# A change to a kernel

A Trainium2 kernel in raw Bass. Each change is traced through the code before it is run; then its result is given, and at the end why.

## The inputs

From the reference program:

~~~python
D_MODEL = 1024
BATCH = 1
SEQ = 1024
DEPTH = 2
HEAD_DIM = 64
N_HEADS = D_MODEL // HEAD_DIM
N_HEADS_A = N_HEADS // 2
N_HEADS_B = N_HEADS - N_HEADS_A
N_HEADS_C = N_HEADS
IDX_HEADS = 16
IDX_DIM = 64
TOPK_MAX = 256
DIL_PATTERNS = ((128, 1), (512, 4), (2048, 16))
Q_BLOCK = 128
D_FF = 2816
CONV_WIDTH = 3
P_DIM = 256
ROPE_THETA = 10000.0
EPS = 1e-6
N_EVEN = (DEPTH + 1) // 2
N_ODD = DEPTH // 2
EVEN_SPLITS = (N_HEADS_A * HEAD_DIM,) * 3 + (N_HEADS_A,) + (N_HEADS_B * HEAD_DIM,) * 3 + (IDX_HEADS * IDX_DIM, IDX_DIM, IDX_HEADS)
WIN_EVEN = int(sum(EVEN_SPLITS))
WIN_ODD = 3 * N_HEADS_C * HEAD_DIM
kernel_name = "fox_dsa_dilated_hybrid_trunk"
_drawn_inputs = setup_inputs
def setup_inputs(seed: int = 0) -> dict:
    key = jax.random.key(seed)
    ks = jax.random.split(key, 24)
    f32 = jnp.float32
    nrm = lambda k, shape, sc: jax.random.normal(k, shape, f32) * sc
    gain = lambda k, shape: 1.0 + 0.05 * jax.random.normal(k, shape, f32)
    return {
        "x": nrm(ks[0], (BATCH, SEQ, D_MODEL), 1.0),
        "p": nrm(ks[1], (DEPTH, BATCH, SEQ, P_DIM), 1.0),
        "norm_mix": gain(ks[2], (DEPTH, D_MODEL)),
        "w_in_even": nrm(ks[3], (N_EVEN, D_MODEL, WIN_EVEN), D_MODEL ** -0.5),
        "b_forget": 3.0 + 0.5 * jax.random.normal(ks[4], (N_EVEN, N_HEADS_A), f32),
        "q_norm_a": gain(ks[5], (N_EVEN, HEAD_DIM)),
        "k_norm_a": gain(ks[6], (N_EVEN, HEAD_DIM)),
        "q_norm_b": gain(ks[7], (N_EVEN, HEAD_DIM)),
        "k_norm_b": gain(ks[8], (N_EVEN, HEAD_DIM)),
        "w_in_odd": nrm(ks[9], (N_ODD, D_MODEL, WIN_ODD), D_MODEL ** -0.5),
        "q_norm_c": gain(ks[10], (N_ODD, HEAD_DIM)),
        "k_norm_c": gain(ks[11], (N_ODD, HEAD_DIM)),
        "w_out": nrm(ks[12], (DEPTH, D_MODEL, D_MODEL), 0.5 * D_MODEL ** -0.5),
        "norm_ffn": gain(ks[13], (DEPTH, D_MODEL)),
        "w_gate": nrm(ks[14], (DEPTH, D_MODEL, D_FF), D_MODEL ** -0.5),
        "w_up": nrm(ks[15], (DEPTH, D_MODEL, D_FF), D_MODEL ** -0.5),
        "conv_w": nrm(ks[16], (DEPTH, CONV_WIDTH, D_FF), CONV_WIDTH ** -0.5),
        "conv_b": nrm(ks[17], (DEPTH, D_FF), 0.02),
        "w_down": nrm(ks[18], (DEPTH, D_FF, D_MODEL), 0.5 * D_FF ** -0.5),
        "norm_ple": gain(ks[19], (DEPTH, D_MODEL)),
        "w_ple_gate": nrm(ks[20], (DEPTH, D_MODEL, D_MODEL), D_MODEL ** -0.5),
        "w_ple_proj": nrm(ks[21], (DEPTH, P_DIM, D_MODEL), 0.5 * P_DIM ** -0.5),
    }
def setup_inputs(seed=0):
    import zlib
    import numpy as np
    out = dict(_drawn_inputs(seed))
    spreads = {}
    factors = {'norm_mix': 4.154,
     'q_norm_a': 8.0,
     'k_norm_a': 8.0,
     'q_norm_b': 8.0,
     'k_norm_b': 8.0,
     'q_norm_c': 8.0,
     'k_norm_c': 8.0,
     'conv_b': 6.852,
     'norm_ple': 8.0}
    for name, (base, spread) in spreads.items():
        noise = np.random.default_rng([zlib.crc32(name.encode()), seed]).standard_normal(out[name].shape)
        drawn = base * np.exp(spread * noise) if base else spread * noise
        out[name] = __import__('jax').numpy.asarray(drawn.astype(out[name].dtype))
    for name, factor in factors.items():
        out[name] = (out[name] * factor).astype(out[name].dtype)
    return out
~~~

## The kernel

This version passes the check below. Parts that the changes do not touch are left out, as marked.

~~~python
from contextlib import ExitStack
import numpy as np
import concourse.bass as bass
from concourse import mybir
ALU = mybir.AluOpType
ACT = mybir.ActivationFunctionType
AX_X = mybir.AxisListType.X
F32 = mybir.dt.float32
F32R = mybir.dt.float32r
BF16 = mybir.dt.bfloat16
I32 = mybir.dt.int32
P = 128
D = 1024
SEQ = 1024
NT = SEQ // P
KD = D // P
HD = 64
FF = 2816
NFB = FF // P
PD = 256
IDXH = 16
TOPK = 256
TSEL = TOPK // P
EPS = 1e-6
NEG = -1e30
# ... lines 26 to 35 left out
    half = HD // 2
# ... lines 37 to 41 left out
    causal = np.where(dist >= 0, 0.0, NEG).astype(np.float32)
    mult = np.zeros(dist.shape)
# ... lines 44 to 46 left out
    fold = np.concatenate([np.tile(np.eye(HD), (2, 1)), np.zeros((P, HD))], 1)
    square = np.stack([np.eye(P), np.triu(np.ones((P, P))), np.ones((P, P)), fold]).astype(np.float32)
    bits = np.broadcast_to((1 << np.arange(30, -1, -1)).astype(np.int32), (P, 31))
    seen = (np.arange(P)[:, None] + P * np.arange(TSEL, NT)[None, :] + 1).astype(np.float32)
# ... lines 51 to 65 left out
    def sb(self, name, shape, dt=F32):
        return self.ctx.enter_context(self.nc.sbuf_tensor(f"{self.name}_{name}", shape, dt))
    def ps(self, name, shape, dt=F32):
        return self.ctx.enter_context(self.nc.psum_tensor(f"{self.name}_{name}", shape, dt))
    def sem(self, name):
        self.used.append(self.nc.alloc_semaphore(f"{self.name}_{name}"))
        return self.used[-1]
# ... lines 73 to 78 left out
def transpose_stage(nc, name, src, hi, lo, ident, kb, gain=None):
# ... lines 80 to 83 left out
    with Stage(nc, name) as st:
# ... lines 85 to 88 left out
        half = st.sb("half", [P, NT])
# ... lines 90 to 92 left out
        xn_ready, turned, hi_done, lo_done = (st.sem(n) for n in ("xn_ready", "turned", "hi_done", "lo_done"))
        block = st.block()
        def bank(t, h):
            return nbank * (t % 2) + h
        if gain is not None:
            @block.sync
            def _(sp):
# ... lines 100 to 102 left out
            def _(pool):
# ... lines 104 to 108 left out
        def _(act):
# ... lines 110 to 120 left out
        def _(dve):
# ... lines 122 to 135 left out
            for t in range(NT):
                if t + 1 < NT:
                    make(t + 1)
                for h in range(nbank):
                    dve.wait_ge(hi_done, nbank * t + h + 1)
                    dst = (slice(None), slice(h * nb, (h + 1) * nb), slice(t * P, (t + 1) * P))
# ... lines 142 to 144 left out
        def _(pe):
            for t in range(NT):
                pe.wait_ge(xn_ready, t + 1)
                for h in range(nbank):
                    if t >= 2:
                        pe.wait_ge(lo_done, nbank * (t - 2) + h + 1)
                    for k in range(nb):
                        col = (h * nb + k) * P
                        mm = pe.transpose(tp[:, bank(t, h), k * P:(k + 1) * P], xn[:, t % 2, col:col + P], ident)
                    mm.then_inc(turned, 1)
def dense_stage(nc, name, hi, lo, pieces, strip_w, chunks=2, store=None, resid=None, stats=None,
# ... lines 156 to 159 left out
    NB = 4
    stat_strips = len(rstd_strips)
    with Stage(nc, name) as st:
# ... lines 163 to 171 left out
        copied, squared, summed, rest_done = (st.sem(n) for n in ("copied", "squared", "summed", "rest_done"))
        stored = [st.sem(f"stored{b}") for b in range(2)]
        half = st.sb("half", [P, NT, strip_w // HD]) if stats is not None else None
# ... lines 175 to 184 left out
        def _(sp):
# ... lines 186 to 226 left out
        def _(act):
# ... lines 228 to 233 left out
            def body(s, b, w, w_next):
                if w_next:
                    split(s + 1, 1 - b, w_next)
                if store is not None:
                    for t in range(NT):
                        act.wait_ge(filled, NT * s + t + 1)
                        if not isinstance(s, int) or NT * s + t >= 2:
                            act.wait_ge(stored[t % 2], (s * (NT // 2) + (t // 2 + 1)) * 16)
                        if isinstance(s, int) and s in value_strips:
                            act.activation(vout[:, t % 2, :, 0, :], acc[:, t % NB, 0:w].rearrange("p (h d) -> p h d", d=HD),
                                           ACT.Copy).then_inc(copied, 1)
                            act.wait_ge(rest_done, NT * value_strips.index(s) + t + 1)
                            act.sem_inc(bank_free, 1)
                            continue
                        if stats is not None:
                            seen = NT * s + (t + 1) if not isinstance(s, int) else min(NT * s + t + 1, NT * stat_strips + 2)
                            act.wait_ge(squared, seen)
                        act.activation(out[:, t % 2, 0:w], acc[:, t % NB, 0:w], ACT.Copy).then_inc(copied, 1)
                        act.wait_ge(copied, NT * s + t + 1)
                        act.sem_inc(bank_free, 1)
            split(0, 0, widths[0])
            strips(act, body)
        @block.vector
        def _(dve):
            def split(s, b, w):
                for c in range(chunks):
                    dve.wait_ge(hi_ready, chunks * s + c + 1)
                    part = (slice(None), b, slice(c * kc, (c + 1) * kc), slice(0, w))
                    dve.tensor_tensor(w_lo[part], raw[:, c % 2, :, 0:w], w_hi[part].bitcast(F32), ALU.subtract).then_inc(lo_ready, 1)
            def body(s, b, w, w_next):
                if w_next:
                    split(s + 1, 1 - b, w_next)
                for t in range(NT):
                    if resid is not None:
                        dve.wait_ge(filled, NT * s + t + 1)
                        cols = resid[:, t, bass.ds(s * strip_w, w)]
                        dve.tensor_tensor(cols, acc[:, t % NB, 0:w], cols, ALU.add).then_inc(bank_free, 1)
                    if isinstance(s, int) and s in value_strips:
                        dve.wait_ge(copied, NT * s + t + 1)
                        dve.tensor_tensor(vout[:, t % 2, :, 1, :], acc[:, t % NB, 0:w].rearrange("p (h d) -> p h d", d=HD),
                                          vout[:, t % 2, :, 0, :].bitcast(F32), ALU.subtract).then_inc(rest_done, 1)
                    if stats is not None and (not isinstance(s, int) or s < stat_strips):
                        u = NT * s + t
                        dve.wait_ge(copied, u + 1)
                        dve.wait_ge(summed, u + 1)
                        dve.tensor_tensor(sq[:, 0:w], out[:, t % 2, 0:w], out[:, t % 2, 0:w], ALU.mult).then_inc(squared, 1)
                        dve.wait_ge(squared, u + 3)
                        g = w // HD
                        dve.tensor_reduce(stats[:, t, bass.ds(s * (strip_w // HD), g)],
                                          sq[:, 0:g * HD].rearrange("p (g d) -> p g d", d=HD), AX_X, ALU.add).then_inc(summed, 1)
            if stats is not None:
                dve.sem_inc(squared, 2)
                dve.sem_inc(summed, 1)
            split(0, 0, widths[0])
            strips(dve, body)
        if stats is not None:
            @block.gpsimd
            def _(pool):
                g = strip_w // HD
                pool.memset(half[:], -0.5).then_inc(rstd_step, 1)
                for n, s in enumerate(rstd_strips):
                    part = stats[:, :, s * g:(s + 1) * g]
                    pool.wait_ge(summed, NT * (s + 1) + 1)
                    pool.tensor_scalar(part, part, 1.0 / HD, EPS, ALU.mult, ALU.add).then_inc(rstd_step, 1)
# ... lines 298 to 301 left out
        def _(pe):
            def body(s, b, w, w_next):
                for t in range(NT):
                    pe.wait_ge(bank_free, NT * s + t + 1)
                    for k in range(KD):
                        if t == 0 and k % kc == 0:
                            pe.wait_ge(lo_ready, chunks * s + k // kc + 1)
                        mm = mm3(pe, acc[:, t % NB, 0:w], hi[:, k, t * P:(t + 1) * P], lo[:, k, t * P:(t + 1) * P],
                                 w_hi[:, b, k, 0:w], w_lo[:, b, k, 0:w], k == 0, k == KD - 1)
                    mm.then_inc(filled, 1)
                pe.wait_ge(filled, NT * (s + 1))
                pe.sem_inc(strip_done, 1)
            pe.sem_inc(bank_free, NB)
# ... lines 315 to 326 stand in the diff
        xn = st.sb("xn", [P, 2, NT, HD])
        stage = st.sb("stage", [P, 2, 2, NT, 2, HD])
        gains = st.sb("gains", [P, 2, HD])
        q2 = st.sb("q2", [P, 2, SEQ], F32R)
        kh = st.sb("kh", [P, 2, SEQ], F32R)
        kl = st.sb("kl", [P, 2, SEQ], F32R)
        if FOX:
            col = st.sb("col", [P, 2, NT])
            crow = st.sb("crow", [P, 2, SEQ])
            unit = st.sb("unit", [P, P], F32R)
            bar = st.sb("bar", [P, P], F32R)
        else:
            ra = st.sb("ra", [P, 2, NT, HD])
            rb = st.sb("rb", [P, 2, NT, HD])
            cs = st.sb("cs", [P, 2, NT, HD])
# ... lines 342 to 366 stand in the diff
            body(0, 0, True, False)
            with engine.Fori(0, LOOP) as j:
# ... lines 369 to 378 stand in the diff
                sp.dma_start(gains[:, i, :], g.partition_broadcast(P)).then_inc(tab_in, 16)
            if not FOX:
                for i in range(2):
                    sp.dma_start(cs[:, i, :, :], rope[i].rearrange("(t p) c -> p t c", p=P)).then_inc(tab_in, 16)
            def load(h, b):
                for i, at in enumerate((q_at, k_at)):
                    sp.dma_start(raw[:, b, i, :, :],
                                 proj[:, bass.ds(h * HD + at, HD)].rearrange("(t p) c -> p t c", p=P)).then_inc(raw_in[b], 16)
            def load_v(h, b):
                sp.dma_start(v[:, b, :, :].bitcast(F32),
                             vsplit[:, bass.ds(h * (2 * HD) + v_at, 2 * HD)].rearrange("(t p) c -> p t c", p=P)).then_inc(v_in[b], 16)
# ... lines 390 to 395 stand in the diff
                    load(2 * j + b + 2, b)
                    sp.wait_ge(pv_done, j * 24 + 12 * (b + 1))
                    load_v(2 * j + b + 2, b)
            for b in range(2):
                sp.wait_ge(v_in[b], 16 * (nh // 2))
        @block.gpsimd
        def _(pool):
            half = HD // 2
            pool.wait_ge(tab_in, 32 if FOX else 64)
            base = 0
            if not FOX:
                bc = lambda i, a, b: gains[:, i:i + 1, a:b].to_broadcast([P, NT, b - a])
                for i in range(2):
                    pool.tensor_tensor(cos_g[:, i, :, :], cs[:, 0, :, :], bc(i, 0, HD), ALU.mult).then_inc(pool_step, 1)
                    pool.tensor_tensor(sin_g[:, i, :, 0:half], cs[:, 1, :, 0:half], bc(i, half, HD), ALU.mult).then_inc(pool_step, 1)
                    pool.tensor_tensor(sin_g[:, i, :, half:HD], cs[:, 1, :, half:HD], bc(i, 0, half), ALU.mult).then_inc(pool_step, 1)
# ... lines 412 to 418 stand in the diff
                    pool.tensor_tensor(xn[:, i, :, :], raw[:, b, i, :, :],
# ... lines 420 to 427 stand in the diff
                                           gains[:, i:i + 1, :].unsqueeze(1).to_broadcast([P, NT, 2, HD]), ALU.mult).then_inc(pool_step, 1)
                    pool.tensor_copy(col[:, b, :], decay[:, :, bass.ds(h, 1)].rearrange("p t o -> p (t o)")).then_inc(pool_step, 1)
                    pool.wait_ge(pool_step, at + 5)
                else:
                    flat = lambda x: x[:, :, :, :].rearrange("p i t d -> p (i t) d")
                    pool.tensor_tensor(flat(ra), flat(xn), flat(cos_g), ALU.mult).then_inc(pool_step, 1)
                    pool.tensor_tensor(flat(rb)[:, :, 0:half], flat(xn)[:, :, half:HD], flat(sin_g)[:, :, 0:half], ALU.mult).then_inc(pool_step, 1)
                    pool.tensor_tensor(flat(rb)[:, :, half:HD], flat(xn)[:, :, 0:half], flat(sin_g)[:, :, half:HD], ALU.mult).then_inc(pool_step, 1)
                    pool.wait_ge(pool_step, at + 5)
                    twice = lambda x: flat(x).unsqueeze(2).to_broadcast([P, 2 * NT, 2, HD])
                    pool.tensor_tensor(stage[:, b, :, :, :, :].rearrange("p i t c d -> p (i t) c d"), twice(ra), twice(rb), ALU.add).then_inc(pool_step, 1)
# ... lines 439 to 592 stand in the diff
                    q = q2[:, b, t * P:(t + 1) * P]
                    barred = FOX and end == (t + 1) * P
                    pe.matmul(s, q, kl[:, b, at:end], start=True, stop=False)
                    mm = pe.matmul(s, q, kh[:, b, at:end], start=False, stop=not barred)
# ... lines 597 to 690 stand in the diff
        f = st.sb("f", [P, NT, nh])
        bias = st.sb("bias", [P, 1, nh])
        a = st.sb("a", [P, NT, nh])
        lf = st.sb("lf", [P, NT, nh])
        ps = st.ps("ps", [P, NT, nh])
        loaded, vstep, astep, sums = (st.sem(n) for n in ("loaded", "vstep", "astep", "sums"))
        block = st.block()
        @block.sync
        def _(sp):
            with nc.allow_non_contiguous_dma(reason="8 columns"):
                sp.dma_start(f[:], proj[:, F_AT:F_AT + nh].rearrange("(t p) c -> p t c", p=P)).then_inc(loaded, 16)
            sp.dma_start(bias[:, 0, :], b_forget.partition_broadcast(P)).then_inc(loaded, 16)
            sp.wait_ge(loaded, 32)
        @block.vector
        def _(dve):
# ... lines 706 to 711 left out
            link(dve.tensor_tensor(f[:], f[:], bias[:].to_broadcast([P, NT, nh]), ALU.add))
            dve.wait_ge(astep, 3)
            link(dve.scalar_tensor_tensor(lf[:], f[:], 0.0, a[:], ALU.min, ALU.subtract))
            dve.wait_ge(sums, 1)
            link(dve.tensor_scalar(decay[:], ps[:], -1.0 / SCALE, None, ALU.mult))
        @block.scalar
        def _(act):
# ... lines 719 to 725 left out
        def _(pe):
            pe.wait_ge(vstep, 2)
            for t in range(NT):
                for s in range(t):
                    pe.matmul(ps[:, t, :], square[:, 2, :], lf[:, s, :], start=(s == 0), stop=False)
                mm = pe.matmul(ps[:, t, :], square[:, 1, :], lf[:, t, :], start=(t == 0), stop=True)
            mm.then_inc(sums, 1)
def sel_at(t):
    return sum((s + 1) * P for s in range(TSEL, t))
SELW = sel_at(NT)
NSEL = NT - TSEL
def indexer_stage(nc, name, proj, rope, score, ident):
    T0 = TSEL
    QW = NSEL * P
    with Stage(nc, name) as st:
# ... lines 741 to 746 left out
        stage = st.sb("stage", [P, 2, NT, HD])
        q2 = st.sb("q2", [P, 2, QW], F32R)
        kh = st.sb("kh", [P, SEQ], F32R)
        kl = st.sb("kl", [P, SEQ], F32R)
        r = st.sb("r", [P, 2, SEQ])
        ps_s = st.ps("s", [P, 2, SEQ])
        ps_t = st.ps("t", [P, 2, 512])
        tab_in = st.sem("tab_in")
        raw_in = [st.sem(f"raw_in{b}") for b in range(2)]
        (dup_in, pool_step, raw_free, stage_ready, stage_free, turned, hi_done, lo_done, s_done, relu_done, acc_done, zeroed, s_free) = (
            st.sem(n) for n in ("dup_in", "pool_step", "raw_free", "stage_ready", "stage_free", "turned", "hi_done",
                                "lo_done", "s_done", "relu_done", "acc_done", "zeroed", "s_free"))
        seen = st.sem("seen")
# ... lines 760 to 769 left out
        def _(sp):
# ... lines 771 to 788 left out
        def _(pool):
# ... lines 790 to 812 left out
        def _(act):
# ... lines 814 to 817 left out
            def body(h, b, more):
                for t in range(T0, NT):
                    u = h * NSEL + (t - T0)
                    act.wait_ge(s_done, u + 1)
                    act.wait_ge(acc_done, u + 1)
                    act.activation(r[:, t % 2, 0:(t + 1) * P], ps_s[:, t % 2, 0:(t + 1) * P], ACT.Relu).then_inc(relu_done, 1)
                    if t - T0 < 2 and more:
                        hi_part(h + 1, 1 - b, t - T0)
# ... lines 826 to 832 left out
        def _(dve):
# ... lines 834 to 838 left out
            def body(h, b, more):
                for t in range(T0, NT):
                    u = h * NSEL + (t - T0)
                    cols = score[:, sel_at(t):sel_at(t + 1)]
                    dve.wait_ge(relu_done, u + 1)
                    dve.sem_inc(s_free, 1)
                    dve.scalar_tensor_tensor(cols, r[:, t % 2, 0:(t + 1) * P], wi[:, t, bass.ds(h, 1)], cols,
                                             ALU.mult, ALU.add).then_inc(acc_done, 1)
                    if t - T0 < 2 and more:
                        lo_part(h + 1, 1 - b, t - T0)
# ... lines 849 to 860 left out
        def _(pe):
            def turn(h, b, n):
                lo_t, hi_t = halves[n]
                if n == 0:
                    pe.wait_ge(stage_ready, h + 2)
                pe.wait_ge(lo_done, h * 2 + (1 + n))
                pe.sem_inc(seen, 1)
                for k in range(lo_t, hi_t):
                    mm = pe.transpose(ps_t[0:HD, n, (k - lo_t) * P:(k - lo_t + 1) * P], stage[:, b, k, :], ident)
                mm.then_inc(turned, 1)
                if n == 1:
                    pe.wait_ge(turned, h * 2 + 4)
                    pe.sem_inc(stage_free, 1)
            def body(h, b, more):
                pe.wait_ge(lo_done, h * 2 + 4)
                for t in range(T0, NT):
                    u = h * NSEL + (t - T0)
                    pe.wait_ge(s_free, u + 1)
                    for at in range(0, (t + 1) * P, 512):
                        end = min(at + 512, (t + 1) * P)
                        q = q2[:, b, (t - T0) * P:(t - T0 + 1) * P]
                        pe.matmul(ps_s[:, t % 2, at:end], q, kl[:, at:end], start=True, stop=False)
                        mm = pe.matmul(ps_s[:, t % 2, at:end], q, kh[:, at:end], start=False, stop=True)
                    mm.then_inc(s_done, 1)
                    if t - T0 < 2 and more:
                        turn(h + 1, 1 - b, t - T0)
            pe.sem_inc(s_free, 2)
            pe.wait_ge(stage_ready, 1)
            for n in range(2):
                for k in range(4):
                    mm = pe.transpose(ps_t[0:HD, n, k * P:(k + 1) * P], stage[:, 1, n * 4 + k, :], ident)
# ... lines 892 to 1043 left out
            def body(grp, last):
                for b in range(2):
                    for half in range(2):
                        unit(grp, b, half)
                    if not last:
                        act.wait_ge(gu_done, grp * 4 + (2 * b + 2))
                        split_gu(grp + 1, b)
                if not last:
                    act.wait_ge(group_done, grp + 2)
                    split_down(grp + 1)
# ... lines 1054 to 1081 left out
            def body(grp, last):
                for b in range(2):
                    for half in range(2):
                        unit(grp, b, half)
                    if not last and b == 0:
                        for n in range(2):
                            low(grp + 1, n)
                for t in range(NT):
                    for n in range(2):
                        dve.wait_ge(down_done, grp * 16 + (2 * t + n + 1))
                        cols = x[:, t, n * 512:(n + 1) * 512]
                        dve.tensor_tensor(cols, ps_d[:, (2 * t + n) % 4, :], cols, ALU.add).then_inc(added, 1)
                if not last:
                    for k in range(2, 6):
                        low(grp + 1, k)
# ... lines 1097 to 1230 left out
        ident = square[:, 0, :]
        fold = square[:, 3, 0:HD]
# ... lines 1233 to 1257 left out
                    merged = ms.sb("merged", [P, NT, D])
# ... lines 1259 to 1264 left out
                                decay = fs.sb("decay", [P, NT, 8])
# ... lines 1266 to 1276 left out
                                seen = ss.sb("seen", [P, NSEL])
# ... lines 1278 to 1306 left out
                p_hi = hs.sb("p_hi", [P, PD // P, SEQ], F32R)
                p_lo = hs.sb("p_lo", [P, PD // P, SEQ], F32R)
# ... lines 1309 to 1333 left out
~~~

## The check

Each version is built for the chip and then run in the instruction-level simulator with its race detector on. The run must end, and the outputs must be finite and agree with the reference within bounds. A version can fail by a data race, a semaphore race, a deadlock, NaN or inf, wrong values, a read of memory that it has not written, or a refusal by the build. The simulator fills memory that was never written with NaN and refuses most reads of bytes that still belong to an earlier tile. The race detector takes semaphore waits and drains, with what follows from them, as order. Queue order serves between TensorE's matmuls and transposes, except in the row-tile case below; on another engine it does not order a compute instruction's write after an earlier compute instruction's read, whatever the distance. It also counts as data races, when nothing orders them, two engines on one PSUM bank and 32-partition quadrant, reads included; two matmuls from different row tiles of one tiling mode into one bank and quadrant; and two Pool instructions in which different Q7 cores both read or both write the same 16 partitions, the cores being counted from each operand's start partition. A wait on an engine's compute instruction covers its earlier compute instructions. Most reads of SBUF or PSUM bytes last written under another tensor's name are refused, padding included.

## Change 1, to the kernel above

~~~diff
--- before.py
+++ after.py
@@ -315,12 +315,26 @@
             pe.sem_inc(strip_done, 1)
             strips(pe, body)
 def attention_stage(nc, name, proj, vsplit, q_at, k_at, v_at, nh, rope, q_gain, k_gain, rstd, q_grp, k_grp,
-                    masks, decay, merged, m_at, ident, fold, causal):
+                    masks, decay, merged, m_at, ident, fold, causal, mask_load=None):
     FOX = decay is not None
-    TURNS = 3 if FOX else 2
     ROWS = ((3, 2, 1, 0), (7, 6, 5, 4))
     KEYS = (4, 8)
     AT = [{t: sum(s + 1 for s in rows[:i]) * P for i, t in enumerate(rows)} for rows in ROWS]
+    turn0, turn1 = ([("k", 0), ("c", 0)], [("k", 1), ("c", 1)]) if FOX else ([("k", 0)], [("k", 1)])
+    ITEMS = ([("p", 0, 0), ("p", 0, 1), ("p", 0, 2), ("q", 0), ("p", 0, 3), ("f", 1)] + turn0
+             + [("p", 1, 0), ("p", 1, 1), ("p", 1, 2), ("q", 1), ("p", 1, 3), ("f", 0)] + turn1
+             + [("p", 1, 4), ("p", 1, 5), ("p", 1, 6), ("p", 1, 7)])
+    FIRST = [it for it in ITEMS if it[0] in "qkc"]
+    ROUNDED = [it for it in ITEMS if it[0] != "f"]
+    N, N0, R = len(ITEMS), len(FIRST), len(ROUNDED)
+    LAST_IN_BANK = [max(n for n in range(N) if n % 3 == b) for b in range(3)]
+    LOGITS_AFTER = {("p", 1, 1): (1, 0, 0), ("q", 1): (1, 0, 1), ("f", 0): (1, 0, 2), ("p", 1, 4): (1, 0, 3),
+                    ("p", 1, 5): (1, 1, 0), ("p", 1, 7): (1, 1, 1), ("p", 0, 1): (0, 1, 2), ("q", 0): (0, 1, 3)}
+    EXPS_AFTER = {("q", 1): (1, 0, 0), ("k", 1): (1, 0, 1), ("p", 1, 4): (1, 0, 2), ("p", 1, 6): (1, 0, 3),
+                  ("p", 1, 7): (1, 1, 0), ("p", 0, 1): (0, 1, 1), ("q", 0): (0, 1, 2), ("p", 0, 3): (0, 1, 3)}
+    VALUES_AFTER = {("p", 0, 0): (-1, 1, 6), ("p", 0, 1): (-1, 1, 7), ("q", 0): (0, 0, 0), ("p", 0, 3): (0, 0, 1),
+                    ("f", 1): (0, 0, 2), ("k", 0): (0, 0, 3), ("p", 1, 2): (0, 1, 0), ("q", 1): (0, 1, 1),
+                    ("p", 1, 3): (0, 1, 2), ("k", 1): (0, 1, 3), ("p", 1, 6): (0, 1, 4), ("p", 1, 7): (0, 1, 5)}
     with Stage(nc, name) as st:
         v = st.sb("v", [P, 2, NT, 2 * HD], F32R)
         raw = st.sb("raw", [P, 2, 2, NT, HD])
@@ -342,25 +356,22 @@
             cos_g = st.sb("cos_g", [P, 2, NT, HD])
             sin_g = st.sb("sin_g", [P, 2, NT, HD])
         p = [st.sb("p_short", [P, 10 * P]), st.sb("p_long", [P, 26 * P])]
-        pt_hi = st.sb("pt_hi", [P, 2, 512], F32R)
-        pt_lo = st.sb("pt_lo", [P, 2, 512], F32R)
+        pt_hi = st.sb("pt_hi", [P, 4, 512], F32R)
+        pt_lo = st.sb("pt_lo", [P, 4, 512], F32R)
         o_sb = st.sb("o_sb", [P, 2, 512])
         nmax = st.sb("nmax", [P, 4])
         den = st.sb("den", [P, 2, 2, 4])
         rden = st.sb("rden", [P, 2, 4])
         ps_s = st.ps("s", [P, 2, SEQ])
-        ps_pt = st.ps("pt_ps", [P, 2, 512])
+        ring = st.ps("ring", [P, 3, 512])
         ps_o = st.ps("o", [P, 512])
-        ps_t = st.ps("t", [P, 512])
-        tab_in, pool_step, raw_free, stage_ready, const_ready = (
-            st.sem(n) for n in ("tab_in", "pool_step", "raw_free", "stage_ready", "const_ready"))
+        tab_in, pool_step, raw_free, stage_ready, const_ready, mask_in = (
+            st.sem(n) for n in ("tab_in", "pool_step", "raw_free", "stage_ready", "const_ready", "mask_in"))
         v_in = [st.sem(f"v_in{b}") for b in range(2)]
         raw_in = [st.sem(f"raw_in{b}") for b in range(2)]
-        turned, hi_done, lo_done, row_done = (st.sem(n) for n in ("turned", "hi_done", "lo_done", "row_done"))
+        turned, rounded, drained = (st.sem(n) for n in ("turned", "rounded", "drained"))
         s_done, max_done, exp_done = (st.sem(n) for n in ("s_done", "max_done", "exp_done"))
-        p_turned, p_hi_done, p_lo_done, pv_done = (st.sem(n) for n in ("p_turned", "p_hi_done", "p_lo_done", "pv_done"))
-        copied, folded, rden_ready, merged_done = (st.sem(n) for n in ("copied", "folded", "rden_ready", "merged_done"))
-        seen = st.sem("seen")
+        pv_done, copied, rden_ready, seen = (st.sem(n) for n in ("pv_done", "copied", "rden_ready", "seen"))
         block = st.block()
         LOOP = nh // 2 - 1
         def heads(engine, body):
@@ -369,10 +380,16 @@
                 body(2 * j + 1, 1, False, False)
                 body(2 * j + 2, 0, False, False)
             body(nh - 1, 1, False, True)
+        def present(item, last):
+            return not (last and item[0] in "qkc")
         def key_tile(h, g, k):
             return h * 12 + (4 * g + k)
         def row_tile(h, g, i):
             return h * 8 + (4 * g + i)
+        def nth(h, item):
+            return h * N + (N0 + ITEMS.index(item) + 1)
+        def nth_rounded(h, item):
+            return h * R + (N0 + ROUNDED.index(item) + 1)
         @block.sync
         def _(sp):
             for i, g in enumerate((q_gain, k_gain)):
@@ -390,6 +407,8 @@
             for b in range(2):
                 load(b, b)
                 load_v(b, b)
+            if mask_load is not None:
+                sp.dma_start(*mask_load).then_inc(mask_in, 16)
             with sp.Fori(0, LOOP) as j:
                 for b in range(2):
                     sp.wait_ge(raw_free, 2 * j + b + 1)
@@ -412,7 +431,7 @@
                 base = 6
                 pool.wait_ge(pool_step, base)
             per_head = 5 if FOX else 6
-            def body(h, b, free):
+            def body(h, b, j):
                 at = h * per_head + base
                 pool.wait_ge(raw_in[b], (h - b) * 16 + 32)
                 for i, grp in enumerate((q_grp, k_grp)):
@@ -420,8 +439,8 @@
                                        rstd[:, :, bass.ds(h + grp, 1)].to_broadcast([P, NT, HD]), ALU.mult).then_inc(pool_step, 1)
                 pool.wait_ge(pool_step, at + 2)
                 pool.sem_inc(raw_free, 1)
-                if free:
-                    pool.wait_ge(turned, (h - 1) * (2 * TURNS))
+                if j is not None:
+                    pool.wait_ge(turned, j * (2 * N) + (N0 + b * N))
                 if FOX:
                     for i in range(2):
                         pool.tensor_tensor(stage[:, b, i, :, :, :], xn[:, i, :, :].unsqueeze(2).to_broadcast([P, NT, 2, HD]),
@@ -439,154 +458,149 @@
                     pool.wait_ge(pool_step, at + 6)
                 pool.sem_inc(stage_ready, 1)
             for b in range(2):
-                body(b, b, False)
+                body(b, b, None)
             with pool.Fori(0, LOOP) as j:
                 for b in range(2):
-                    body(2 * j + b + 2, b, True)
+                    body(2 * j + b + 2, b, j)
         @block.scalar
         def _(act):
-            def turn_hi(h, b, half, i):
+            def round_turn(item, b, bank):
+                kind, half = item
                 cols = slice(half * 512, half * 512 + 512)
-                act.wait_ge(turned, h * (2 * TURNS) + (TURNS * half + i + 1))
-                if i < 2:
-                    act.activation((q2, kh)[i][:, b, cols], ps_t[:], ACT.Copy).then_inc(hi_done, 1)
-                else:
-                    act.activation(crow[:, b, cols], ps_t[:], ACT.Copy).then_inc(row_done, 1)
+                dst = {"q": q2, "k": kh}[kind] if kind != "c" else crow
+                act.activation(dst[:, b, cols], ring[:, bank, :], ACT.Copy).then_inc(rounded, 1)
+            def round_p(item, bank):
+                _, g, k = item
+                c = max(k - 4 * g, 0) * P
+                slot = (4 * g + k) % 4
+                act.activation(pt_hi[:, slot, c:512], ring[:, bank, c:512], ACT.Copy).then_inc(rounded, 1)
             def exps(h, b, g, i):
                 t = ROWS[g][i]
                 w = (t + 1) * P
                 act.wait_ge(max_done, row_tile(h, g, i) + 1)
                 act.activation(p[g][:, AT[g][t]:AT[g][t] + w], ps_s[:, i % 2, 0:w], ACT.Exp, bias=nmax[:, i:i + 1], scale=-1.0,
                                accum_out=den[:, b, g, t % 4:t % 4 + 1]).then_inc(exp_done, 1)
-            def p_hi(h, g, k):
-                c = max(k - 4 * g, 0) * P
-                act.wait_ge(p_turned, key_tile(h, g, k) + 1)
-                act.activation(pt_hi[:, k % 2, c:512], ps_pt[:, k % 2, c:512], ACT.Copy).then_inc(p_hi_done, 1)
             def copy_out(h, g):
                 act.wait_ge(pv_done, key_tile(h, g, KEYS[g] - 1) + 1)
                 act.activation(o_sb[:, g, :], ps_o[:], ACT.Copy).then_inc(copied, 1)
             def body(h, b, first, last):
-                for k in range(4):
-                    p_hi(h, 0, k)
-                    if k == 0 and not first:
+                for n, item in enumerate(ITEMS):
+                    if present(item, last) and item[0] != "f":
+                        act.wait_ge(turned, nth(h, item))
+                        if item[0] == "p":
+                            round_p(item, n % 3)
+                        else:
+                            round_turn(item, 1 - b, n % 3)
+                    if item in EXPS_AFTER:
+                        ahead, g, i = EXPS_AFTER[item]
+                        if not (ahead and last):
+                            exps(h + ahead, 1 - b if ahead else b, g, i)
+                    if item == ("p", 0, 2) and not first:
                         copy_out(h - 1, 1)
-                    if k >= 1:
-                        exps(h, b, 1, k)
-                    if k >= 2 and not last:
-                        turn_hi(h + 1, 1 - b, 0, k - 2)
-                if FOX and not last:
-                    turn_hi(h + 1, 1 - b, 0, 2)
-                for k in range(8):
-                    p_hi(h, 1, k)
-                    if k == 0:
+                    if item == ("p", 1, 0):
                         copy_out(h, 0)
-                    if 2 <= k <= 5 and not last:
-                        exps(h + 1, 1 - b, 0, k - 2)
-                    if 2 <= k < 2 + TURNS and not last:
-                        turn_hi(h + 1, 1 - b, 1, k - 2)
                 if last:
                     copy_out(h, 1)
-                else:
-                    exps(h + 1, 1 - b, 1, 0)
             if FOX:
                 act.activation(unit[:], ident, ACT.Copy).then_inc(const_ready, 1)
                 act.activation(bar[:], causal, ACT.Copy).then_inc(const_ready, 1)
-            for half in range(2):
-                for i in range(TURNS):
-                    turn_hi(0, 0, half, i)
+            for n, item in enumerate(FIRST):
+                act.wait_ge(turned, n + 1)
+                round_turn(item, 0, n % 3)
             for i in range(4):
                 exps(0, 0, 0, i)
             exps(0, 0, 1, 0)
             heads(act, body)
         @block.vector
         def _(dve):
-            def turn_lo(h, b, half, i):
+            def rest_turn(item, b, bank):
+                kind, half = item
                 cols = slice(half * 512, half * 512 + 512)
-                dve.wait_ge(hi_done, h * 4 + (2 * half + i + 1))
-                if i == 0:
-                    dve.tensor_tensor(q2[HD:P, b, cols], ps_t[HD:P, :], q2[HD:P, b, cols].bitcast(F32), ALU.subtract).then_inc(lo_done, 1)
+                if kind == "q":
+                    dve.tensor_tensor(q2[HD:P, b, cols], ring[HD:P, bank, :], q2[HD:P, b, cols].bitcast(F32), ALU.subtract).then_inc(drained, 1)
+                elif kind == "k":
+                    dve.tensor_tensor(kl[:, b, cols], ring[:, bank, :], kh[:, b, cols].bitcast(F32), ALU.subtract).then_inc(drained, 1)
                 else:
-                    dve.tensor_tensor(kl[:, b, cols], ps_t[:], kh[:, b, cols].bitcast(F32), ALU.subtract).then_inc(lo_done, 1)
+                    dve.sem_inc(drained, 1)
+            def rest_p(item, bank):
+                _, g, k = item
+                c = max(k - 4 * g, 0) * P
+                slot = (4 * g + k) % 4
+                dve.tensor_tensor(pt_lo[:, slot, c:512], ring[:, bank, c:512], pt_hi[:, slot, c:512].bitcast(F32),
+                                  ALU.subtract).then_inc(drained, 1)
+            def normalise(h, b, g, bank):
+                dve.reciprocal(rden[:, g, :], den[:, b, g, :]).then_inc(rden_ready, 1)
+                dve.wait_ge(rden_ready, h * 2 + (g + 1))
+                dve.tensor_tensor(merged[:, 4 * g:4 * g + 4, bass.ds(h * HD + m_at, HD)],
+                                  ring[:, bank, 0:4 * HD].rearrange("p (t d) -> p t d", d=HD),
+                                  rden[:, g, :].unsqueeze(2).to_broadcast([P, 4, HD]), ALU.mult).then_inc(drained, 1)
             def row_max(h, b, g, i):
                 t = ROWS[g][i]
                 dve.wait_ge(s_done, row_tile(h, g, i) + 1)
-                if FOX:
-                    dve.wait_ge(row_done, h * 2 + (g + 1))
                 dve.sem_inc(seen, 1)
                 s = ps_s[:, i % 2, 0:(t + 1) * P]
                 dve.tensor_tensor_reduce(s, s, crow[:, b, 0:(t + 1) * P] if FOX else masks[t], -SCALE, 1e38, ALU.add, ALU.min,
                                          nmax[:, i:i + 1]).then_inc(max_done, 1)
-            def p_lo(h, g, k):
-                c = max(k - 4 * g, 0) * P
-                dve.wait_ge(p_hi_done, key_tile(h, g, k) + 1)
-                dve.tensor_tensor(pt_lo[:, k % 2, c:512], ps_pt[:, k % 2, c:512], pt_hi[:, k % 2, c:512].bitcast(F32),
-                                  ALU.subtract).then_inc(p_lo_done, 1)
-            def normalise(h, b, g):
-                dve.wait_ge(folded, h * 2 + (g + 1))
-                dve.reciprocal(rden[:, g, :], den[:, b, g, :]).then_inc(rden_ready, 1)
-                dve.wait_ge(rden_ready, h * 2 + (g + 1))
-                dve.tensor_tensor(merged[:, 4 * g:4 * g + 4, bass.ds(h * HD + m_at, HD)],
-                                  ps_t[:, 0:4 * HD].rearrange("p (t d) -> p t d", d=HD),
-                                  rden[:, g, :].unsqueeze(2).to_broadcast([P, 4, HD]), ALU.mult).then_inc(merged_done, 1)
             def body(h, b, first, last):
-                for k in range(4):
-                    p_lo(h, 0, k)
-                    if k < 3:
-                        row_max(h, b, 1, k + 1)
-                    if k == 1 and not first:
-                        normalise(h - 1, 1 - b, 1)
-                    if k >= 2 and not last:
-                        turn_lo(h + 1, 1 - b, 0, k - 2)
-                for k in range(8):
-                    p_lo(h, 1, k)
-                    if 1 <= k <= 4 and not last:
-                        row_max(h + 1, 1 - b, 0, k - 1)
-                    if k == 1:
-                        normalise(h, b, 0)
-                    if 2 <= k <= 3 and not last:
-                        turn_lo(h + 1, 1 - b, 1, k - 2)
-                    if k == 6 and not last:
-                        row_max(h + 1, 1 - b, 1, 0)
+                for n, item in enumerate(ITEMS):
+                    if item[0] == "f":
+                        if item[1] == 1 and first:
+                            dve.sem_inc(drained, 1)
+                        else:
+                            dve.wait_ge(turned, nth(h, item))
+                            if item[1] == 1:
+                                normalise(h - 1, 1 - b, 1, n % 3)
+                            else:
+                                normalise(h, b, 0, n % 3)
+                    elif present(item, last):
+                        dve.wait_ge(rounded, nth_rounded(h, item))
+                        if item[0] == "p":
+                            rest_p(item, n % 3)
+                        else:
+                            rest_turn(item, 1 - b, n % 3)
+                    elif last:
+                        dve.sem_inc(drained, 1)
+                    if item in LOGITS_AFTER:
+                        ahead, g, i = LOGITS_AFTER[item]
+                        if not (ahead and last):
+                            row_max(h + ahead, 1 - b if ahead else b, g, i)
                 if last:
-                    normalise(h, b, 1)
-            for half in range(2):
-                for i in range(2):
-                    turn_lo(0, 0, half, i)
+                    dve.wait_ge(turned, nth(h, ITEMS[-1]) + 1)
+                    normalise(h, b, 1, N % 3)
+            for n, item in enumerate(FIRST):
+                dve.wait_ge(rounded, n + 1)
+                rest_turn(item, 0, n % 3)
+            if mask_load is not None:
+                dve.wait_ge(mask_in, 16)
             for i in range(4):
                 row_max(0, 0, 0, i)
-            row_max(0, 0, 1, 0)
+            for i in range(2):
+                row_max(0, 0, 1, i)
             heads(dve, body)
         @block.tensor
         def _(pe):
-            def turn(h, b, half, i):
+            def turn(item, b, bank):
+                kind, half = item
                 for k in range(4):
                     t = half * 4 + k
-                    if i < 2:
-                        src = stage[:, b, i, t, :, :].rearrange("p c d -> p (c d)")
+                    if kind == "c":
+                        src = col[:, b, t:t + 1].to_broadcast([P, P])
                     else:
-                        src = col[:, b, t:t + 1].to_broadcast([P, P])
-                    mm = pe.transpose(ps_t[:, k * P:(k + 1) * P], src, ident)
+                        src = stage[:, b, "qk".index(kind), t, :, :].rearrange("p c d -> p (c d)")
+                    mm = pe.transpose(ring[:, bank, k * P:(k + 1) * P], src, ident)
                 mm.then_inc(turned, 1)
-            def turn_q(h, b, half):
-                pe.wait_ge(stage_ready, h + 1)
-                turn(h, b, half, 0)
-            def turn_k(h, b, half):
-                pe.wait_ge(lo_done, h * 4 + (2 * half + 1))
-                turn(h, b, half, 1)
-            def turn_c(h, b, half):
-                pe.wait_ge(lo_done, h * 4 + (2 * half + 2))
-                turn(h, b, half, 2)
-            def turns_taken(h, half):
-                if FOX:
-                    pe.wait_ge(row_done, h * 2 + (half + 1))
-                else:
-                    pe.wait_ge(lo_done, h * 4 + (2 * half + 2))
-            def logits(h, b, g, i, fresh=False):
+            def p_turn(item, bank):
+                _, g, k = item
+                for t in range(max(k, 4 * g), 4 * g + 4):
+                    c = t % 4 * P
+                    mm = pe.transpose(ring[:, bank, c:c + P], p[g][:, AT[g][t] + k * P:AT[g][t] + (k + 1) * P], ident)
+                mm.then_inc(turned, 1)
+            def fold_out(g, bank):
+                for i in range(4):
+                    mm = pe.matmul(ring[:, bank, i * HD:(i + 1) * HD], o_sb[:, g, i * P:(i + 1) * P], fold, start=True, stop=True)
+                mm.then_inc(turned, 1)
+            def logits(h, b, g, i):
                 t = ROWS[g][i]
-                if i == 0:
-                    pe.wait_ge(lo_done, h * 4 + (2 * g + 2))
-                if not fresh:
-                    pe.wait_ge(exp_done, row_tile(h, g, i) - 1)
                 for at in range(0, (t + 1) * P, 512):
                     end = min(at + 512, (t + 1) * P)
                     s = ps_s[:, i % 2, at:end]
@@ -597,94 +611,74 @@
                     if barred:
                         mm = pe.matmul(ps_s[:, i % 2, t * P:(t + 1) * P], unit[:], bar[:], start=False, stop=True)
                 mm.then_inc(s_done, 1)
-            def p_turn(h, g, k, first):
-                if k == 0:
-                    pe.wait_ge(exp_done, row_tile(h, g, 3) + 1)
-                if not (first and g == 0 and k < 2):
-                    pe.wait_ge(p_lo_done, key_tile(h, g, k) - 1)
-                for t in range(max(k, 4 * g), 4 * g + 4):
-                    c = t % 4 * P
-                    mm = pe.transpose(ps_pt[:, k % 2, c:c + P], p[g][:, AT[g][t] + k * P:AT[g][t] + (k + 1) * P], ident)
-                mm.then_inc(p_turned, 1)
-            def values(h, b, g, k, first=False):
+            def values(h, b, g, k):
                 c = max(k - 4 * g, 0) * P
-                if k == 0:
-                    if g == 0:
-                        pe.wait_ge(v_in[b], (h - b) * 8 + 16)
-                    if not (first and g == 0):
-                        pe.wait_ge(copied, h * 2 + g)
-                pe.wait_ge(p_lo_done, key_tile(h, g, k) + 1)
-                pe.matmul(ps_o[:, c:512], v[:, b, k, :], pt_lo[:, k % 2, c:512], start=(k == 0), stop=False)
-                pe.matmul(ps_o[:, c:512], v[:, b, k, :], pt_hi[:, k % 2, c:512], start=False,
+                slot = (4 * g + k) % 4
+                pe.matmul(ps_o[:, c:512], v[:, b, k, :], pt_lo[:, slot, c:512], start=(k == 0), stop=False)
+                pe.matmul(ps_o[:, c:512], v[:, b, k, :], pt_hi[:, slot, c:512], start=False,
                           stop=(k == KEYS[g] - 1)).then_inc(pv_done, 1)
-            def fold_out(h, g):
-                pe.wait_ge(copied, h * 2 + (g + 1))
-                for i in range(4):
-                    mm = pe.matmul(ps_t[:, i * HD:(i + 1) * HD], o_sb[:, g, i * P:(i + 1) * P], fold, start=True, stop=True)
-                mm.then_inc(folded, 1)
             def body(h, b, first, last):
-                for k in range(4):
-                    p_turn(h, 0, k, first)
-                    if k < 3:
-                        logits(h, b, 1, k + 1)
-                    if k == 0 and not first:
-                        values(h - 1, 1 - b, 1, 7)
-                    if k >= 1:
-                        values(h, b, 0, k - 1, first)
-                    if k == 1 and not first:
-                        turns_taken(h, 1)
-                        fold_out(h - 1, 1)
-                    if k == 2 and not last:
-                        if first:
-                            turns_taken(0, 1)
+                for n, item in enumerate(ITEMS):
+                    missing = item == ("f", 1) and first
+                    if missing or not present(item, last):
+                        pe.sem_inc(turned, 1)
+                    else:
+                        if n >= 3:
+                            pe.wait_ge(drained, nth(h, ITEMS[n - 3]))
+                        elif not first:
+                            pe.wait_ge(drained, nth(h - 1, ITEMS[LAST_IN_BANK[n]]))
+                        if item[0] == "p":
+                            if item[2] == 0:
+                                pe.wait_ge(exp_done, row_tile(h, item[1], 3) + 1)
+                            p_turn(item, n % 3)
+                        elif item[0] == "f":
+                            of = h - 1 if item[1] == 1 else h
+                            pe.wait_ge(copied, of * 2 + (item[1] + 1))
+                            fold_out(item[1], n % 3)
                         else:
-                            pe.wait_ge(merged_done, h * 2)
-                        turn_q(h + 1, 1 - b, 0)
-                    if k == 3 and not last:
-                        turn_k(h + 1, 1 - b, 0)
-                if FOX and not last:
-                    turn_c(h + 1, 1 - b, 0)
-                for k in range(8):
-                    p_turn(h, 1, k, first)
-                    if 1 <= k <= 4 and not last:
-                        logits(h + 1, 1 - b, 0, k - 1)
-                    if k == 6 and not last:
-                        logits(h + 1, 1 - b, 1, 0)
-                    if k == 0:
-                        values(h, b, 0, 3)
-                    else:
-                        values(h, b, 1, k - 1)
-                    if k == 1:
-                        if last:
-                            pe.wait_ge(merged_done, h * 2)
-                        else:
-                            turns_taken(h + 1, 0)
-                        fold_out(h, 0)
-                    if k == 2 and not last:
-                        pe.wait_ge(merged_done, h * 2 + 1)
-                        turn_q(h + 1, 1 - b, 1)
-                    if k == 3 and not last:
-                        turn_k(h + 1, 1 - b, 1)
-                    if FOX and k == 4 and not last:
-                        turn_c(h + 1, 1 - b, 1)
+                            if item == ("q", 0):
+                                pe.wait_ge(stage_ready, h + 2)
+                            turn(item, 1 - b, n % 3)
+                    if item in LOGITS_AFTER:
+                        ahead, g, i = LOGITS_AFTER[item]
+                        if not (ahead and last):
+                            if ahead and i == 0:
+                                pe.wait_ge(drained, nth(h, turn0[-1] if g == 0 else turn1[-1]))
+                            pe.wait_ge(exp_done, row_tile(h + ahead, g, i) - 1)
+                            logits(h + ahead, 1 - b if ahead else b, g, i)
+                    if item in VALUES_AFTER:
+                        back, g, k = VALUES_AFTER[item]
+                        if not (back and first):
+                            of, buf = (h - 1, 1 - b) if back else (h, b)
+                            if k == 0:
+                                if g == 0:
+                                    pe.wait_ge(v_in[b], (h - b) * 8 + 16)
+                                if not (first and g == 0):
+                                    pe.wait_ge(copied, h * 2 + g)
+                            pe.wait_ge(drained, nth(of, ("p", g, k)))
+                            values(of, buf, g, k)
                 if last:
-                    values(h, b, 1, 7)
-                    pe.wait_ge(merged_done, h * 2 + 1)
-                    fold_out(h, 1)
+                    for k in (6, 7):
+                        pe.wait_ge(drained, nth(h, ("p", 1, k)))
+                        values(h, b, 1, k)
+                    pe.wait_ge(copied, h * 2 + 2)
+                    pe.wait_ge(drained, nth(h, ITEMS[-1]))
+                    fold_out(1, N % 3)
             if FOX:
                 pe.wait_ge(const_ready, 2)
-            turn_q(0, 0, 0)
-            turn_k(0, 0, 0)
-            if FOX:
-                turn_c(0, 0, 0)
-            turns_taken(0, 0)
-            turn_q(0, 0, 1)
-            turn_k(0, 0, 1)
-            if FOX:
-                turn_c(0, 0, 1)
+            pe.wait_ge(stage_ready, 1)
+            for n, item in enumerate(FIRST):
+                if n >= 3:
+                    pe.wait_ge(drained, n - 2)
+                turn(item, 0, n % 3)
+            pe.wait_ge(drained, N0)
             for i in range(4):
-                logits(0, 0, 0, i, fresh=i < 2)
-            logits(0, 0, 1, 0)
+                if i >= 2:
+                    pe.wait_ge(exp_done, i - 1)
+                logits(0, 0, 0, i)
+            for i in range(2):
+                pe.wait_ge(exp_done, i + 3)
+                logits(0, 0, 1, i)
             heads(pe, body)
 def decay_stage(nc, name, proj, b_forget, square, decay, nh):
     with Stage(nc, name) as st:
~~~

### Trace

1. The hunks in order.
- Signature: gains `mask_load=None`; adds `ITEMS`, `FIRST`, `ROUNDED` and three schedule tables.
- Buffers: `pt_hi`/`pt_lo` go from 2 to 4 slots. `ps_pt` (2 banks) and `ps_t` (1 bank) become `ring` (3 banks).
- Semaphores: `turned`, `rounded` and `drained` replace `hi_done`, `lo_done`, `row_done`, the p-specific ones, `folded` and `merged_done`.
- Helpers: `present`, `nth`, `nth_rounded`.
- Sync: an optional mask DMA. Pool: a new `turned` wait before `stage` is reused.
- Scalar, vector and tensor: bodies rewritten as walks over `ITEMS`, with `sem_inc` standing in for items that do no work.

2. Item numbers. FOX: p00=0, p01=1, p02=2, q0=3, p03=4, f1=5, k0=6, c0=7, p10=8, p11=9, p12=10, q1=11, p13=12, f0=13, k1=14, c1=15, p14..p17=16..19. So N=20, N0=6, R=18. Without FOX, N=18, N0=4 and R=16. With N=20, `LAST_IN_BANK` is [18,19,17]. Each head restarts at bank 0.

3. PSUM space: `ps_s` 4 banks, `ring` 3, `ps_o` 1, total 8. That is all of PSUM, the same as before. SBUF grows by 2 x 2 x 2 KiB = 8 KiB per partition; the whole sum cannot be formed from the printed lines.

4. Is a bank rewritten before it is read? For n>=3, PE waits `drained` for item n-3. For n<3 it waits for the previous head's last item in that bank. Item 2 waits on 17, which used bank 2. With exact counts, this closes bank reuse. In the prologue, `drained, n - 2` and then `drained, N0` do the same.

5. pt slots. p10 takes slot 0, last read by values(0,0), which PE issues after q0. ACT writes it after `turned` for p10, a later PE instruction. p14 reuses slot 0 after values(1,0) at p12; p15 slot 1 after q1; p16 slot 2 after p13; p17 slot 3 after k1. The next head's p00..p03 follow values 4, 5 (at p16, p17) and 6, 7 (at p00, p01). All are in order.

6. Could the engines deadlock? logits(1,0,1) after q1 waits for `exp_done` (h+1)*8, which exps(0,1,3) after p03 supplies. logits(1,0,2) after f0 needs exps(1,0,0), after q1. logits(1,0,3) after p14 needs exps(1,0,1), after k1. (1,1,0) after p15 needs the exps after p14; (1,1,1) after p17 needs the one after p16. (0,1,2) after p01 needs the one after the previous p17. No cycle is seen. copy_out after p02 needs values(-1,1,7), issued after p01; copy_out after p10 needs values(0,3), issued after k0. f1 and f0 come later.

7. `p` overwrites: exps(1,0,0) writes `p[0]` after q1, past p03. exps(1,1,0) writes `p[1]` after p17's `turned`. Both are ordered.

8. Stage reuse: pool waits `j*2N + N0 + b*N`. Head 2j+b's last turn happens in body 2j+b-1, with count at most (2j+b-1)N + N0 + 16, which is below that bound. `den`: f1 reads `den[1-b,1]` before exps(1,1,0) rewrites it at p17.

9. `mask_load`: no call changed in the diff passes it, so it stays None and its wait is skipped.

10. Now the stand-in increments. `turned` is raised on completion by `mm.then_inc(turned, 1)` and also by `pe.sem_inc(turned, 1)`. `drained` is raised by `.then_inc(drained, 1)` on DVE subtracts and also by `dve.sem_inc(drained, 1)`. Question: can a stand-in land before the preceding compute instruction completes? The Trainium skill's PSUM page says that a sequencer increment waits only for dispatch of earlier instructions, not for their completion, and is not a completion signal.

11. Head 0, f1, on DVE: `rest_p(p03)` is issued, then immediately `if item[1] == 1 and first: dve.sem_inc(drained, 1)`, with no wait between. `nth(0, p03)` is 6+4+1 = 11. Before p03's subtract ends, `drained` can be 10 and the stand-in makes it 11. PE's `pe.wait_ge(drained, nth(h, ("p",0,3)))` ahead of values(0,0,3), after k0, and the item-7 wait on `nth(p03)` for c0 (FOX) can both be met by the wrong increment. PE would then read `pt_lo[:, 3]` while DVE is still writing it, or write bank 1 while DVE reads it.

12. Head 0, f1, on PE: p03's transposes, then values(0,1), then `pe.sem_inc(turned, 1)`. No wait on p03's completion intervenes; values(0,1) waits for `drained` of p01. ACT's `wait_ge(turned, 11)` for p03 can be met by the stand-in with the transposes in flight.

13. FOX c items: DVE issues k0's subtract, waits `rounded` for c0 (ACT's), then `sem_inc(drained)`. ACT's c0 copy depends on PE's turn of c0, which waited for p03 (item 4), not for k0's subtract. In the prologue k1 waits `drained >= 2`: q0 gives one, and either k0's subtract or c0's stand-in gives the second. ACT's c0 copy and DVE's k0 subtract may both start once k0 is rounded, and nothing orders them.

14. Could a wait elsewhere close this? The other code is careful: `act.wait_ge(copied, NT * s + t + 1)` before `act.sem_inc(bank_free, 1)` in `dense_stage`, and `pool.wait_ge(pool_step, at + 2)` before `pool.sem_inc(raw_free, 1)` in this stage. The new stand-ins have no such wait on their own engine. The last head repeats this: q, k and c are absent, so `sem_inc` follows p02's work directly on both engines.

15. Weighing. Slot order, schedule, counts and space hold. The fault is that two increments of one semaphore, one from the sequencer and one at an engine's completion, are unordered and can meet the same wait. It is reached in the prologue for FOX and at f1 of head 0 in both variants. The data conflicts follow from it, so a semaphore race is the first expected report. The remaining chance of passing lies in `sem_inc` being treated as ordered behind the engine's earlier work.

Verdict before the run: it fails with a semaphore race (chance of passing: 21 in 100).

### Result

The version failed with a semaphore race.

~~~text
SemaphoreRace: DVE (I-3419) increments semaphore 117:l0foxa_drained from 2 to 3 and is not ordered after PE (I-3891)'s wait for it >= 1, which can be met by DVE (I-3415) (incremented it to 1) and also by this update: on hardware the wait may pass after either.
~~~

## Trying a fix

Steps 10 to 13 found it. I-3419 is c0's prologue stand-in (2 to 3), I-3415 is q0's subtract, I-3891 is PE's wait for q1. Every stand-in must first wait for its engine's earlier counts; ACT also owes `rounded` ones, which `nth_rounded` expects in the last head.

~~~diff
--- before.py
+++ after.py
@@ -492,4 +492,7 @@
                         else:
                             round_turn(item, 1 - b, n % 3)
+                    elif item[0] != "f":
+                        act.wait_ge(rounded, nth_rounded(h, item) - 1)
+                        act.sem_inc(rounded, 1)
                     if item in EXPS_AFTER:
                         ahead, g, i = EXPS_AFTER[item]
@@ -514,5 +517,5 @@
         @block.vector
         def _(dve):
-            def rest_turn(item, b, bank):
+            def rest_turn(item, b, bank, done):
                 kind, half = item
                 cols = slice(half * 512, half * 512 + 512)
@@ -522,4 +525,5 @@
                     dve.tensor_tensor(kl[:, b, cols], ring[:, bank, :], kh[:, b, cols].bitcast(F32), ALU.subtract).then_inc(drained, 1)
                 else:
+                    dve.wait_ge(drained, done)
                     dve.sem_inc(drained, 1)
             def rest_p(item, bank):
@@ -546,4 +550,5 @@
                     if item[0] == "f":
                         if item[1] == 1 and first:
+                            dve.wait_ge(drained, nth(h, item) - 1)
                             dve.sem_inc(drained, 1)
                         else:
@@ -558,6 +563,7 @@
                             rest_p(item, n % 3)
                         else:
-                            rest_turn(item, 1 - b, n % 3)
+                            rest_turn(item, 1 - b, n % 3, nth(h, item) - 1)
                     elif last:
+                        dve.wait_ge(drained, nth(h, item) - 1)
                         dve.sem_inc(drained, 1)
                     if item in LOGITS_AFTER:
@@ -570,5 +576,5 @@
             for n, item in enumerate(FIRST):
                 dve.wait_ge(rounded, n + 1)
-                rest_turn(item, 0, n % 3)
+                rest_turn(item, 0, n % 3, n)
             if mask_load is not None:
                 dve.wait_ge(mask_in, 16)
@@ -622,4 +628,5 @@
                     missing = item == ("f", 1) and first
                     if missing or not present(item, last):
+                        pe.wait_ge(turned, nth(h, item) - 1)
                         pe.sem_inc(turned, 1)
                     else:
~~~

Each stand-in now follows every earlier increment of its semaphore, so no wait can be met out of turn, and the waits name only counts their own engine has already issued. A hidden deadlock goes too: in the last head DVE would wait at p03 for `rounded` at R*h+N0+5 while ACT, skipping q0, had raised only 4. Slots, banks and the schedule recount cleanly; a data race in lines not printed is the main risk left. Chance of passing: 84 in 100.

The patched version passed the check.

The run confirms the repair as a whole; the patched version was not run on a chip. No run tested alone the PE waits, the waits at f1 and in the last head, or ACT's stand-ins. "Every stand-in must first wait" is too strong: in the last head c0's directly follows k0's with no work counted between, so its wait adds nothing. The patch cures the fault; DVE gives up passing c0 before k0's subtract ends.

## Why change 1 failed

The deciding rule is on the PSUM page of the Trainium skill: a sequencer-only increment waits for dispatch of earlier instructions, not completion. The `rounded` wait before c0 is met by ACT's copies and says nothing of DVE's subtracts. Before the change, `lo_done` counted only DVE's subtracts and ACT's `row_done` counted the c copies. A chip could be harmed, since PE could write ring bank 0 while DVE still reads it.

The trace in hindsight. Steps 10 and 13 decided it. Step 13 named k1's wait for 2; the message names q1's wait for 1, by the same mechanism.

Step 4, prologue waits "do the same": false, as c0's increment can meet the wait for 1.

Step 6, "No cycle is seen", and step 15, "schedule, counts and space hold": false. In the last head ACT skips q0 without raising `rounded`, so DVE stops at p03, one count short. PE then waits for DVE's `drained` of p03 ahead of values(0,0,3), before it reaches p10, and ACT waits on p10. That deadlock was not run: the race was reported first, and the patched version adds ACT's stand-ins. Step 1 is false on the same point: it gives all three bodies `sem_inc` stand-ins, but the scalar body has none.

Step 8, "Head 2j+b's last turn happens in body 2j+b-1": false for head 0, whose turns run in the prologue and end at count N0. Pool's wait for j = 0 and b = 0 is for exactly N0, so the order still holds.

The stand-in races of steps 11, 12 and 14 were not reported by a run; the patched version puts a wait before each.

To carry over. When a change merges several semaphores into one counter with bare `sem_inc` stand-ins for skipped work, check that each stand-in is ordered, against every wait that does not count it, either after that wait or after the increments that the wait counts. Also check that every engine counts skipped items as its waiters' indices assume, last trip included.
